# A change to a kernel

A Trainium2 kernel in Tile. Each change is traced through the code before it is run; then its result is given, and at the end why.

## The inputs

From the reference program:

~~~python
D_MODEL = 2048
BATCH = 1
SEQ = 256
DEPTH = 2
EPS = 1e-6
D_MIX = D_MODEL
GDN_HEADS = 8
GDN_DK = 128
GDN_DV = 128
GDN_CONV = 4
GDN_CHUNK = 64
MLA_HEADS = 4
MLA_Q_RANK = 448
MLA_KV_RANK = 128
MLA_NOPE = 128
MLA_ROPE = 64
MLA_DV = 128
MLA_BLOCK = 128
ROPE_THETA = 10000.0
SWA_HEADS = 8
SWA_KV_HEADS = 2
SWA_DH = 64
SWA_WINDOW = 128
D_FF = 5632
FFN_CONV = 3
GDN_QK = GDN_HEADS * GDN_DK
GDN_V = GDN_HEADS * GDN_DV
MLA_OUT = MLA_HEADS * MLA_DV
SWA_OUT = SWA_HEADS * SWA_DH
SWA_KV = SWA_KV_HEADS * SWA_DH
IN_SIZES = (GDN_QK, GDN_QK, GDN_V, GDN_V, GDN_HEADS, GDN_HEADS,
            MLA_Q_RANK, MLA_KV_RANK, MLA_ROPE,
            SWA_OUT, SWA_KV, SWA_KV)
D_IN = int(sum(IN_SIZES))
IN_SPLITS = tuple(int(s) for s in np.cumsum(IN_SIZES)[:-1])
N_MOD = 6
kernel_name = 'hybrid_gdn_mla_swa_parallel_heads'
~~~

The reference program's inputs, by name, type and shape:

~~~text
x: float32 [1, 256, 2048]
c: float32 [1, 2048]
positions: int32 [1, 256]
ada_w: float32 [2, 2048, 12288]
ada_b: float32 [2, 12288]
mix_pre_norm: float32 [2, 2048]
mix_post_norm: float32 [2, 2048]
w_in: float32 [2, 2048, 5520]
w_out: float32 [2, 2048, 2048]
gdn_conv: float32 [2, 4, 3072]
gdn_a_log: float32 [2, 8]
gdn_dt_bias: float32 [2, 8]
gdn_norm: float32 [2, 128]
mla_q_norm: float32 [2, 448]
mla_w_uq: float32 [2, 448, 768]
mla_kv_norm: float32 [2, 128]
mla_w_ukv: float32 [2, 128, 1024]
swa_sinks: float32 [2, 8]
ffn_pre_norm: float32 [2, 2048]
ffn_post_norm: float32 [2, 2048]
ffn_w_up: float32 [2, 2048, 11264]
ffn_conv: float32 [2, 3, 11264]
ffn_conv_b: float32 [2, 11264]
ffn_w_down: float32 [2, 5632, 2048]
~~~

## The kernel

This version passes the check below. Parts that the changes do not touch are left out, as marked.

~~~python
import math
import numpy as np
import concourse.bacc as bacc
import concourse.bass as bass
import concourse.tile as tile
from concourse import mybir
from concourse.bass_utils import run_bass_kernel_spmd
F32 = mybir.dt.float32
F32R = mybir.dt.float32r
I32 = mybir.dt.int32
AF = mybir.ActivationFunctionType
ALU = mybir.AluOpType
D = 2048
S = 256
KT = D // 128
# ... lines 16 to 21 left out
HW = 258
ADA_MIX = 160
# ... lines 24 to 29 stand in the diff
T_Q = 9
# ... lines 31 to 86 left out
class Lane:
    def __init__(self, g=None, ready=0.0):
        self.g = g
        self.ready = ready
        self.slack = 0.0
class Paced:
    def __init__(self, kern, eng, name):
        self.kern = kern
        self.eng = eng
        self.name = name
    def __getattr__(self, op):
        f = getattr(self.eng, op)
# ... lines 99 to 102 left out
class PacedPool:
    def __init__(self, kern, pool, bufs):
        self.kern = kern
        self.pool = pool
        self.bufs = bufs
    def tile(self, shape, dt, tag, name, bufs=None):
        t = self.pool.tile(shape, dt, tag=tag, name=name, **({} if bufs is None else dict(bufs=bufs)))
        self.kern.slot(tag, bufs or self.bufs, t)
        return t
# ... lines 112 to 118 left out
class Kern:
    def __init__(self, tc, io, out, depth):
        self.tc = tc
        self.nc = PacedCore(self, tc.nc)
        self.t = dict(pe=0.0, dve=0.0, act=0.0, pool=0.0, dma=0.0)
        self.main = self.lane = Lane()
# ... lines 125 to 130 stand in the diff
        self.gens = []
# ... lines 132 to 140 left out
    def region(ap):
# ... lines 142 to 153 stand in the diff
        self.notes += 1
        out = k["out"] if "out" in k else a[0]
        ops = [(x, True) for x in (out, k.get("accum_out")) if x is not None]
        ops += [(x, False) for x in list(a) + list(k.values()) if hasattr(x, "ap") and x is not out and x is not k.get("accum_out")]
        n = 1
        for d in out.shape[1:]:
            n *= d
# ... lines 161 to 167 stand in the diff
        else:
            ap = sum(hasattr(k.get(x), "ap") for x in ("scalar", "scale", "bias"))
            if eng == "pe":
                w = a[1] if len(a) > 1 else k["lhsT"]
                c = n / 2400 + 0.003 if w.dtype == F32R else 0.02 if w.shape[0] <= 32 else 0.015 + n * 0.0018
            elif eng == "dve":
                c = 0.068 + n / 960 + 0.062 * ap
            elif eng == "act":
                c = 0.05 + n * 0.00085 + 0.13 * (ap > 0) + 0.07 * (ap > 1)
# ... lines 177 to 191 stand in the diff
            i = min(range(len(s)), key=lambda i: last(s[i]))
# ... lines 193 to 199 stand in the diff
        return len(self.widx) - 1
    def add_a(self, l, ft, hf, fin=None):
        self.stream.append(("a", l, ft, hf, fin))
    def add_f(self, fn):
        self.stream.append(("f", fn))
    def emit_dma(self, upto):
        nc = self.nc
        while self.n_dma <= min(upto, len(self.stream) - 1):
# ... lines 208 to 211 left out
            raw = self.raw_p.tile([128, 1024], F32, tag="raw", name="raw")
# ... lines 213 to 219 stand in the diff
                _, l, ft, hf, _ = it
# ... lines 221 to 223 left out
    def emit_conv(self, upto):
        nc = self.nc
        while self.n_conv <= min(upto, len(self.stream) - 1):
            self.emit_dma(self.n_conv + self.raw_bufs - 1)
            it = self.stream[self.n_conv]
            lane = self.lane
            self.lane = Lane()
            if it[0] == "f":
                self.n_conv += 1
                it[1]()
                self.lane = lane
                continue
            raw = self.raws.pop(self.n_conv)
            if it[0] == "w":
                n = it[2] * 128
                hi = self.hl_p.tile([128, 1024], F32R, tag="hi", name="hi")
                lo = self.hl_p.tile([128, 1024], F32R, tag="lo", name="lo")
# ... lines 241 to 244 left out
            else:
                _, l, ft, hf, fin = it
# ... lines 247 to 254 left out
            self.lane = lane
            self.n_conv += 1
    def emit_conv_w(self, w, look):
        def at(w):
            return self.widx[w] if w < len(self.widx) else len(self.stream) - 1
        self.emit_conv(at(w + min(look, LOOK_MIN)))
        while self.n_conv <= at(w + look) and self.t["dve"] < self.t["pe"] + AHEAD:
            self.emit_conv(self.n_conv)
    def cs(self, name):
# ... lines 264 to 270 left out
    def tmp(self, w=256):
        if w > 256:
            return self.tmp_p.tile([128, 384], F32, tag="w", name="w", bufs=3)[:, :w]
        return self.tmp_p.tile([128, 256], F32, tag="t", name="t")[:, :w]
    def col(self, w=2):
        return self.col_p.tile([128, 8], F32, tag="c", name="c")[:, :w]
# ... lines 277 to 282 stand in the diff
    def small(self, tag, dt=F32):
        return self.mix_p.tile([128, 256], dt, tag=tag, name=tag)
# ... lines 285 to 297 stand in the diff
    def after(self, n, g):
        for _ in range(n):
            yield
        yield from g
    def tick(self):
        n = self.notes
        for lane in list(self.gens):
            if lane.ready > self.t["pe"] + lane.slack:
                continue
            self.lane = lane
            try:
                lane.slack = next(lane.g) or 0.0
            except StopIteration:
                self.gens.remove(lane)
        self.lane = self.main
        return self.notes > n
    def wait_tick(self):
        if not self.tick():
            ts = [t for t in (lane.ready - lane.slack for lane in self.gens) if t > self.t["pe"]]
            if ts:
                self.t["pe"] = min(ts)
    def flush(self):
        while self.gens:
            self.wait_tick()
    def run_until(self, cond):
        for _ in range(2000):
            if cond():
# ... lines 325 to 330 stand in the diff
        t = self.st["done"].get(key)
        if t is None:
            return False
        self.lane.ready = max(self.lane.ready, t)
        return t <= self.t["pe"]
    def ss_cols(self, ps, sqs):
        nc = self.nc
        one = self.cs("ones")[:, 0:1]
# ... lines 339 to 342 left out
    def diag_cols(self, col):
        dg = self.tmp()
        for T in range(2):
            sl = slice(T * 128, (T + 1) * 128)
            self.nc.vector.tensor_scalar(out=dg[:, sl], in0=self.cs("ident"), scalar1=col[:, T:T + 1], scalar2=None, op0=ALU.mult)
        return dg
    def bcast_diag(self, ps, dg):
        self.nc.tensor.matmul(ps, lhsT=self.cs("ones"), rhs=dg, start=True, stop=True)
# ... lines 351 to 440 left out
        ps = self.sd(2)
# ... lines 442 to 449 left out
    def pre_rs_b(self):
        ps = self.sd(256)
        self.bcast_cols(ps, self.rsc)
        self.nc.scalar.copy(out=self.rs, in_=ps)
    def post(self, l, sub, m, x, nxt):
# ... lines 455 to 460 left out
        ps = self.sd(256)
        self.bcast_cols(ps, c)
        def step(i):
# ... lines 464 to 466 left out
            if 0 <= k < KT:
# ... lines 468 to 471 left out
                elif k % 4 == 3:
                    nc.sync.dma_start(out=self.out[:, k - 3:k + 1, :], in_=x[:, k - 3:k + 1, :])
            k = i - 2
            if nxt is not None and 0 <= k < KT:
                nc.vector.scalar_tensor_tensor(out=self.hl[:, k, :256], in0=x[:, k, :], scalar=self.acol[:, k:k + 1],
# ... lines 477 to 483 stand in the diff
        pss = [self.mm() for _ in ids[:-1]] + [self.sd(HW)]
        n = 0
        for kg in range(4):
            while n < 4 * kg + 6:
                step(n)
                n += 1
            def fn(cv):
                for k in range(4):
                    kk = 4 * kg + k
                    for i in range(N_FIRST):
                        j = 4 * (i % 2) + k
                        self.mm3(pss[i], cv[i // 2][0][:, j, :], cv[i // 2][1][:, j, :], self.hh[:, kk, :], self.hl[:, kk, :],
# ... lines 496 to 502 stand in the diff
        self.pre_rs_a()
    def h_tile(self, f, epi, after=None):
        w = 256 if self.normed else HW
        ps = self.mm(w)
        for i, c in enumerate(f[1:]):
            k0 = 16 - 8 * (len(f) - 1 - i)
            def fn(cv):
                for k in range(8):
                    kk = k0 + k
                    self.mm3(ps, cv[0][0][:, k, :], cv[0][1][:, k, :], self.hh[:, kk, :w], self.hl[:, kk, :w],
                             i == 0 and k == 0, kk == 15)
            self.piece([c], fn)
# ... lines 515 to 521 stand in the diff
        self.h_tile(ids[0], epi, self.pre_rs_b)
        for f in ids[1:]:
            self.h_tile(f, epi)
    def split_products(self, ids):
        nc = self.nc
        for t, c in ids:
            ps = self.mm(256)
            def fn(cv):
                for k in range(8):
                    self.mm3(ps, cv[0][0][:, k, :], cv[0][1][:, k, :], self.hh[:, k, :256], self.hl[:, k, :256], k == 0, k == 7)
            self.piece([c], fn)
# ... lines 533 to 538 left out
            self.spawn(self.copy_gen(ps, p, slice(0, 16) if t == T_AB else slice(0, 128)))
            self.tick()
# ... lines 541 to 548 stand in the diff
            else:
# ... lines 550 to 555 left out
    def ev_gen(self, ps, out, r=slice(0, 128), t=None):
# ... lines 557 to 561 left out
    def conv_gen(self, ps, u, y, taps, n, bias=0.0, t=None):
# ... lines 563 to 573 left out
    def mix_layer(self, l, step):
# ... lines 575 to 577 left out
        st = self.st = {}
# ... lines 579 to 582 left out
        st["gc"] = self.col_p.tile([128, 2, 8], F32, tag="gc", name="gc", bufs=1)
        st["beta"] = self.col_p.tile([128, 2, 8], F32, tag="beta", name="beta", bufs=1)
        st["bp"] = self.col_p.tile([128, 8, 2], F32, tag="bp", name="bp", bufs=1)
        st["irk"] = self.col_p.tile([128, 8, 2], F32, tag="irk", name="irk", bufs=1)
        st["ssq"] = self.col_p.tile([128, 8, 2], F32, tag="ssq", name="ssq", bufs=1)
        st["sink8"] = self.col_p.tile([128, 8], F32, tag="sink8", name="sink8", bufs=1)
        st["swkv"] = self.big_p.tile([128, 512], F32, tag="swkv", name="swkv")
# ... lines 590 to 595 stand in the diff
                return self.epi_ab(ps)
            elif t < T_Q:
                return self.epi_k(t - T_K, ps)
            elif t < T_V:
                return self.epi_q(t - T_Q, ps)
            elif t < T_SK:
                return self.epi_v(t - T_V, ps)
            elif t == T_SK:
                return self.epi_sq(ps, st["swkv"][:, 0:256])
            elif t == T_SV:
                return self.epi_sv(ps)
            elif t < T_CQ:
                i = t - T_SQ
                return self.epi_sq(ps, None, i)
            elif t < T_CKV:
                return self.epi_cq(t - T_CQ, ps)
            elif t == T_CKV:
                return self.epi_ckv(ps)
            return self.epi_z(t - T_Z, ps)
# ... lines 615 to 617 left out
        if l == 0:
# ... lines 619 to 621 left out
            for f in ids[:T_Z]:
                self.h_tile(f, epi)
# ... lines 624 to 633 left out
        for f in ids[:N_UQ]:
            self.h_tile(f, epi)
        self.uq(l)
        st["att"] = self.big_p.tile([128, 5, 384], F32, tag="B0", name="att")
        for i in range(2):
            self.spawn(self.chain([self.swa_gen(l, t, i) for t in range(i, 4, 2)]))
        self.ukv(l)
        for i in range(2):
            self.spawn(self.chain([self.mla_gen(l, h, i) for h in range(i, 4, 2)]))
        for f in ids[N_UQ:]:
            self.h_tile(f, epi)
        self.run_until(lambda: all(("g", h) in st["done"] for h in range(8)))
# ... lines 646 to 651 left out
        for hf in range(2):
            for ct in range(16):
                ps = self.mm(256)
                def fn(cv):
                    for k in range(8):
                        self.mm3(ps, cv[0][0][:, k, :], cv[0][1][:, k, :], *self.mix[8 * hf + k], k == 0, k == 7)
                self.piece([self.out_ids[l][hf][ct]], fn)
                self.spawn(self.m_gen(m, ct, ps, hf == 0, hf == 1))
# ... lines 660 to 662 left out
    def m_gen(self, m, ct, ps, first, last):
# ... lines 664 to 669 stand in the diff
            nc.vector.tensor_tensor(out=m[:, ct, :], in0=m[:, ct, :], in1=ps, op=ALU.add)
        if last:
# ... lines 672 to 674 left out
            else:
                self.last_sq = self.tmp()
                nc.vector.tensor_tensor(out=self.last_sq, in0=m[:, ct, :], in1=m[:, ct, :], op=ALU.mult)
    def epi_ab(self, ps):
        nc = self.nc
# ... lines 680 to 685 stand in the diff
        for T in range(2):
            nc.tensor.transpose(pt[:, T * 16:(T + 1) * 16], u[:16, T * 128:(T + 1) * 128], self.cs("ident")[:16, :16])
        w = self.tmp().rearrange("p (i t n) -> p i t n", t=2, n=8)
# ... lines 689 to 712 left out
        V.scalar_tensor_tensor(out=st["gc"], in0=lg, scalar=-1.0, in1=t5[:, 0:1, :].to_broadcast([128, 2, 8]),
# ... lines 714 to 719 stand in the diff
        nc = self.nc
        st = self.st
        g = self.tmp(384)
        nc.vector.tensor_scalar(out=g[:, 0:256], in0=self.cs("rle"), scalar1=st["gc"][:, 0, h:h + 1], scalar2=None, op0=ALU.mult)
        nc.vector.tensor_scalar(out=g[:, 256:384], in0=self.cs("rle")[:, 0:128], scalar1=st["gc"][:, 1, h:h + 1], scalar2=None,
                                op0=ALU.mult)
        yield
        ps = self.sd(384)
        nc.tensor.matmul(ps[:, 0:256], lhsT=self.cs("lgt"), rhs=g[:, 0:256], start=True, stop=False)
        nc.tensor.matmul(ps[:, 128:256], lhsT=self.cs("ones"), rhs=g[:, 256:384], start=False, stop=True)
        nc.tensor.matmul(ps[:, 256:384], lhsT=self.cs("lgt"), rhs=g[:, 256:384], start=True, stop=True)
# ... lines 731 to 733 left out
        for o in (0, 256):
            nc.vector.tensor_tensor(out=E[:, o:o + 128], in0=E[:, o:o + 128], in1=self.cs("rle")[:, 0:128], op=ALU.mult)
        self.mark("E", h)
    def epi_k(self, h, ps):
# ... lines 738 to 745 stand in the diff
        yield
        while not self.has("E", h):
            yield
        ps = self.sd()
# ... lines 750 to 755 stand in the diff
        nc.vector.reciprocal(bp, sse)
# ... lines 757 to 763 left out
        self.mark("N", h)
        if all(("N", i) in st["done"] for i in range(8)):
            self.spawn(self.base_gen())
    def base_gen(self):
        nc = self.nc
        st = self.st
# ... lines 770 to 788 left out
        for _ in range(4):
# ... lines 790 to 808 left out
        nc.gpsimd.dma_start(out=st["E"][:, 3072:4096], in_=self.dx)
# ... lines 810 to 815 stand in the diff
            self.spawn(self.chain([self.solve_gen(h) for h in range(i, 8, 3)]))
    def epi_q(self, h, ps):
# ... lines 818 to 823 stand in the diff
        nc.scalar.activation(out=qs, in_=qs, func=AF.Silu)
        nc.scalar.activation(out=sq, in_=qs, func=AF.Square)
        yield
        while not self.has("N", h):
            yield
        ks = st["k"][h]
        ps = self.sd()
# ... lines 831 to 836 stand in the diff
        for T, sl in ((0, slice(0, 256)), (1, slice(256, 384))):
            nc.vector.scalar_tensor_tensor(out=E[:, sl], in0=ps[:, sl], scalar=st["bp"][:, h, T:T + 1], in1=E[:, sl],
                                           op0=ALU.mult, op1=ALU.mult)
        self.mark("P", h)
    def epi_v(self, h, ps):
# ... lines 842 to 854 stand in the diff
                                 scale=st["irk"][:, h, T:T + 1])
        st["v"][h] = V
        self.mark("V", h)
    def solve_gen(self, h):
        nc = self.nc
        st = self.st
        mm = nc.tensor.matmul
# ... lines 862 to 865 left out
        ps = self.sd(64)
        t = self.col_p.tile([128, 64], F32, tag="t32", name="t32", bufs=3)
# ... lines 868 to 875 left out
        ps = self.sd(128)
# ... lines 877 to 891 left out
        while not (self.has("V", h) and self.has("P", h)):
# ... lines 893 to 895 left out
        for T in range(2):
            v = V[:, T * 128:T * 128 + 128]
            if T:
                ps = self.sd(128)
# ... lines 900 to 902 left out
            ps = self.sd(128)
# ... lines 904 to 906 left out
            ps = self.sd(128)
# ... lines 908 to 910 left out
            ps = self.sd(128)
# ... lines 912 to 917 stand in the diff
        mm(ps[:, 128:256], lhsT=P[:, 256:384], rhs=V[:, 128:256], start=False, stop=True)
        ss = self.col()
        o = self.tmp()
# ... lines 921 to 932 left out
        yield
# ... lines 934 to 939 stand in the diff
    def epi_z(self, h, ps):
# ... lines 941 to 949 stand in the diff
            nc.scalar.activation(out=u, in_=u, func=AF.Silu, bias=b)
        yield
        while not self.has("o", h):
            yield
# ... lines 954 to 967 stand in the diff
        w = self.vc(self.l, "qnorm")[r, i:i + 1]
        hi, lo = st["cq"][r, 0, i, :], st["cq"][r, 1, i, :]
        nc.scalar.activation(out=hi, in_=u[r], func=AF.Copy, scale=w)
        sq = self.tmp()
# ... lines 972 to 974 left out
        ps = self.sd(2)
        self.ss_cols(ps, [(sq, r)])
# ... lines 977 to 982 stand in the diff
# ... lines 983 to 987 left out
        ps = self.sd(512)
        pm = self.cs("perm")
# ... lines 990 to 995 stand in the diff
# ... lines 996 to 998 left out
        t = self.tmp()
# ... lines 1000 to 1002 left out
    def epi_ckv(self, ps):
# ... lines 1004 to 1009 stand in the diff
# ... lines 1010 to 1015 left out
        ps = self.sd(256)
# ... lines 1017 to 1022 left out
# ... lines 1023 to 1028 stand in the diff
        cq = st["cq"]
        for c in range(3):
            pss = [self.mm(256) for _ in range(2)]
            def fn(cv):
                for i in range(2):
                    for k in range(4):
                        r = slice(0, 64) if k == 3 else slice(0, 128)
                        self.mm3(pss[i], cv[0][0][r, 4 * i + k, :], cv[0][1][r, 4 * i + k, :], cq[r, 0, k, :], cq[r, 1, k, :],
                                 k == 0, k == 3)
            self.piece([self.uq_ids[l][c]], fn)
            self.spawn(self.uq_gen(c, pss))
            self.tick()
# ... lines 1041 to 1046 stand in the diff
                self.nc.scalar.copy(out=q, in_=pss[i])
        else:
            self.rope(st["rope"][:, 0, :], st["rope"][:, 1, :], pss[0], pss[1])
            self.mark("uq")
        yield
    def ukv(self, l):
        nc = self.nc
        st = self.st
# ... lines 1055 to 1057 left out
        def fn(cv):
            wh, wl = cv[0]
            mm = nc.tensor.matmul
            for h in range(4):
                ps = self.mm(256)
# ... lines 1063 to 1068 stand in the diff
                vh = wh[:, 4:8, :].rearrange("p a b -> p (a b)")
# ... lines 1070 to 1074 left out
        self.piece([self.ukv_ids[l]], fn)
        self.tick()
    def attend_gen(self, zs, ms, scales, extra):
# ... lines 1078 to 1080 left out
        for i in range(n):
# ... lines 1082 to 1088 left out
            nms.append(nm)
        yield
        ds = []
        for i in range(n):
# ... lines 1093 to 1096 left out
            ss.append(s)
# ... lines 1098 to 1109 left out
    def p_transpose(self, P, PT):
        nc = self.nc
        ps = self.sd(384)
        for i in range(3):
            sl = slice(i * 128, i * 128 + 128)
            nc.tensor.transpose(ps[:, sl], P[:, sl], self.cs("ident"))
        nc.scalar.copy(out=PT, in_=ps)
    def mla_gen(self, l, h, wk):
        nc = self.nc
        st = self.st
# ... lines 1120 to 1122 left out
        ps = self.sd(384)
# ... lines 1124 to 1130 left out
        z = st["att"][:, 4, :] if wk == 0 else self.tmp(384)
        m = self.col()
        mc = self.cs("maskc")
# ... lines 1134 to 1136 left out
        yield from self.attend_gen([z], [m], st["cqss"][:, 4, :], None)
# ... lines 1138 to 1140 left out
        ps = self.sd(256)
        nc.tensor.matmul(ps, lhsT=V[:, 0, h * 128:h * 128 + 128], rhs=PT[:, 0:256], start=True, stop=False)
        nc.tensor.matmul(ps[:, 128:256], lhsT=V[:, 1, h * 128:h * 128 + 128], rhs=PT[:, 256:384], start=False, stop=True)
# ... lines 1144 to 1161 stand in the diff
        q, k, V = st["sq", t], st["swkv"][:, 0:256], st["swkv"][:, 256:512]
        zs = PTs = [st["att"][:, 2 * wk + i, :] for i in range(2)]
        for i in range(2):
            nc.scalar.mul(zs[i], self.cs("negd"), 8.0 * 2.0 ** -(t + 4 * i + 1))
        yield
        ms = []
        for i in range(2):
            h = t + 4 * i
            r = slice(64 * i, 64 * i + 64)
            ps = self.sd(384)
# ... lines 1172 to 1178 left out
            ms.append(m)
        yield from self.attend_gen(zs, ms, None, [self.rows[:, l, 16 + t + 4 * i:17 + t + 4 * i] for i in range(2)])
# ... lines 1181 to 1183 left out
        ps = self.sd(256)
# ... lines 1185 to 1189 left out
        yield from self.split_gen(12 + t, ps, self.mix, False)
        yield
    def ffn_layer(self, l, step):
# ... lines 1193 to 1199 left out
        def epi(t, ps):
            f, up = t // 2, t % 2
            yield
            y = ys[:, t % 8, :]
            ch = f + N_FF * up
            yield from self.conv_gen(ps, us[t // 4 % 2][:, t % 4, :], y, self.vc(l, "fconv")[:, ch * 3:ch * 3 + 3], 3, self.vc(l, "fb")[:, ch:ch + 1])
            if not up:
                nc.scalar.activation(out=y, in_=y, func=AF.Gelu_apprx_tanh)
                hold[f] = y
            else:
                nc.vector.tensor_tensor(out=y, in0=y, in1=hold.pop(f), op=ALU.mult)
                yield
                yield from self.split_gen(f, y, act)
        ids = self.up_ids[l]
        for gi, (f0, f1) in enumerate(FF_GROUPS):
# ... lines 1215 to 1220 left out
            for ct in range(16):
                ps = self.mm(256)
                for i, c in enumerate(self.down_ids[l][gi][ct]):
                    n = min(8, f1 - f0 - 8 * i)
                    def fn(cv):
# ... lines 1226 to 1235 left out
    def build_stream(self):
        io = self.io
        L = self.L
# ... lines 1239 to 1272 left out
        for l in range(L):
# ... lines 1274 to 1307 left out
            for hf in range(2):
                o = []
                for ct in range(16):
                    if l == 0 and pos[0] >= 160:
                        plan[0] = 0.0
                    o.append(add(io["w_out"][l, ct, hf]))
                outs.append(o)
# ... lines 1315 to 1321 left out
            for gi, (f0, f1) in enumerate(FF_GROUPS):
                if gi == 0:
                    self.up_first[l] = [self.add_w(src[c]) for c in range(2 * N_FIRST)]
                for t in range(2 * f0 if gi else N_FIRST, 2 * f1):
                    ids.append([t, add(src[2 * t]), add(src[2 * t + 1])])
                d = []
                for ct in range(16):
                    if pos[0] >= 192 * (l + 1) + ADA_FFN:
                        plan[0] = 0.0
                    d.append([add(io["down"][l, ct, :, k:min(k + 8, f1), :]) for k in range(f0, f1, 8)])
                downs.append(d)
# ... lines 1333 to 1335 left out
    def run(self):
        tc = self.tc
        nc = self.nc
        from contextlib import ExitStack
        with ExitStack() as es:
            en = es.enter_context
# ... lines 1342 to 1351 stand in the diff
            self.ps_s = PacedPool(self, en(tc.tile_pool(name="pss", bufs=4, space=bass.MemoryType.PSUM)), 4)
# ... lines 1353 to 1357 left out
            self.hl = const.tile([128, KT, HW], F32R, name="hl")
# ... lines 1359 to 1361 left out
            self.pw = const.tile([128, 16], F32, name="pw")
# ... lines 1363 to 1389 left out
def in_perm():
    gq, gk, gv, gz, ga, gb = 0, 1024, 2048, 3072, 4096, 4104
    cq, ckv, kr = 4112, 4560, 4688
# ... lines 1393 to 1417 left out
def col_chunks(w, firsts):
    L, _, n = w.shape
# ... lines 1420 to 1429 left out
def layout(inp):
    a = {n: np.asarray(v) for n, v in inp.items()}
    L = a["w_in"].shape[0]
# ... lines 1433 to 1484 left out
~~~

## The check

Each version is built for the chip and then run in the instruction-level simulator with its race detector on. The run must end, and the outputs must be finite and agree with the reference within bounds. A version can fail by a data race, a semaphore race, a deadlock, NaN or inf, wrong values, a read of memory that it has not written, or a refusal by the build. The simulator fills memory that was never written with NaN and refuses most reads of bytes that still belong to an earlier tile. Tile gives a tile its slot at its first write; tiles of one tag take their slots in the order in which the code first writes them, while other ready work may be reordered; a deadlock over slots is found when the kernel is built. The race detector takes semaphore waits and drains, with what follows from them, as order. Queue order serves between TensorE's matmuls and transposes, except in the row-tile case below; on another engine it does not order a compute instruction's write after an earlier compute instruction's read, whatever the distance. It also counts as data races, when nothing orders them, two engines on one PSUM bank and 32-partition quadrant, reads included; two matmuls from different row tiles of one tiling mode into one bank and quadrant; and two Pool instructions in which different Q7 cores both read or both write the same 16 partitions, the cores being counted from each operand's start partition. A wait on an engine's compute instruction covers its earlier compute instructions. Most reads of SBUF or PSUM bytes last written under another tensor's name are refused, padding included.

## Change 1, to the kernel above

~~~diff
--- before.py
+++ after.py
@@ -24,6 +24,9 @@
 ADA_FFN = 104
 LOOK_MIN = 1
 AHEAD = 6.0
+N_TMP = 16
+KEEP = 2
+KEEP_SOLVE = 3
 SOFT = 1.5
 T_AB = 0
 T_K = 1
@@ -125,6 +128,9 @@
         self.notes = 0
         self.regs = {}
         self.slots = {}
+        self.free = N_TMP - KEEP
+        self.taken = [0, 0]
+        self.main_live = 0
         self.io = io
         self.out = out
         self.L = depth
@@ -142,12 +148,17 @@
         st = ap.ap[0][0]
         p0, lo = (ap.offset // st, ap.offset % st) if st else (0, ap.offset)
         return lo, lo + 1 + sum(s * (n - 1) for s, n in ap.ap[1:]), p0, p0 + ap.ap[0][1]
-    def touch(self, ap, write, t):
+    def touch(self, eng, ap, write, t):
         lo, hi, p0, p1 = key = self.region(ap)
         regs = self.regs.setdefault(ap.name, {})
-        for (l, h, a, b), (w, weng, r) in regs.items():
+        for (l, h, a, b), (w, we, r, re) in regs.items():
             if l < hi and lo < h and a < p1 and p0 < b:
-                t = max(t, w, r if write else 0.0)
+                if we != eng:
+                    t = max(t, w + 0.08)
+                elif eng != "pe":
+                    t = max(t, w + 0.04)
+                if write and re != eng:
+                    t = max(t, r + 0.08)
         return t, regs, key
     def note(self, eng, op, a, k):
         lane = self.lane
@@ -161,7 +172,7 @@
         t = self.t[eng] if op != "dma_start" else max(lane.ready, self.t["dma"], self.t["pe"])
         uses = []
         for ap, w in ops:
-            t, regs, key = self.touch(ap, w, t)
+            t, regs, key = self.touch(eng, ap, w, t)
             uses.append((regs, key, w))
         if op == "dma_start":
             end = t + 2.5
@@ -177,15 +188,18 @@
             else:
                 c = 0.65
             self.t[eng] = t + c
-            end = t + c + 0.08
+            end = t + c
         for regs, key, w in uses:
-            pw, pe, pr = regs.get(key, (0.0, eng, 0.0))
-            regs[key] = (end, eng, pr) if w else (pw, pe, max(pr, end))
-        lane.ready = max(lane.ready, end)
+            o = regs.get(key, (0.0, "", 0.0, ""))
+            if w:
+                regs[key] = (end, eng, o[2], o[3])
+            elif end >= o[2]:
+                regs[key] = (o[0], o[1], end, eng)
+        lane.ready = max(lane.ready, end + 0.08)
     def slot(self, tag, bufs, tile):
         s = self.slots.setdefault(tag, [])
         def last(name):
-            return max([0.0] + [max(w, r) for w, _, r in self.regs.get(name, {}).values()])
+            return max([0.0] + [max(w, r) for w, _, r, _ in self.regs.get(name, {}).values()])
         name = tile.name
         t = 0.0
         if len(s) >= bufs:
@@ -193,7 +207,7 @@
             t = last(s[i])
             self.regs.pop(s.pop(i), None)
         s.append(name)
-        self.regs[name] = {(0, 1 << 30, 0, 128): (t, "", t)}
+        self.regs[name] = {(0, 1 << 30, 0, 128): (t, "", t, "")}
     def add_w(self, ap):
         self.widx.append(len(self.stream))
         self.stream.append(("w", ap, ap.shape[1]))
@@ -213,7 +227,7 @@
             n = it[2] if it[0] == "w" else 8
             r = self.regs[raw.name]
             self.t["dma"] = max(self.t["dma"], r[0, 1 << 30, 0, 128][0]) + n * 0.183
-            r[0, 1 << 30, 0, 128] = (self.t["dma"] + 2.0, "", 0.0)
+            r[0, 1 << 30, 0, 128] = (self.t["dma"] + 2.0, "", 0.0, "")
             if it[0] == "w":
                 nc.sync.dma_start(out=raw[:, :n * 128].rearrange("p (k f) -> p k f", f=128), in_=it[1])
             else:
@@ -277,6 +291,9 @@
     def sd(self, w=512):
         return self.ps_s.tile([128, 512], F32, tag="sd", name="sd")[:, :w]
     def mm(self, w=HW):
+        while self.main_live >= 4:
+            self.wait_tick()
+        self.main_live += 1
         return self.ps_m.tile([128, 512], F32, tag="mm", name="mm")[:, :w]
     def big(self, tag, w=4096, dt=F32):
         return self.big_p.tile([128, w], dt, tag=tag, name=tag)
@@ -285,13 +302,20 @@
     def rpow(self, out, in_, e):
         n = in_.shape[1]
         self.nc.gpsimd.tensor_tensor(out=out, in0=in_, in1=self.pw[:, e * 8:e * 8 + n], op=ALU.pow)
+    def main_done(self, ps):
+        if not ps.name.startswith("sd"):
+            self.main_live -= 1
     def mm3(self, ps, wh, wl, hh, hl, start, stop):
         mm = self.nc.tensor.matmul
         mm(ps, wh, hh, start=start, stop=False)
         mm(ps, wh, hl, start=False, stop=False)
         mm(ps, wl, hh, start=False, stop=stop)
-    def spawn(self, g):
-        self.gens.append(Lane(g, self.lane.ready))
+    def spawn(self, g, turn=False):
+        lane = Lane(g, self.lane.ready)
+        if turn:
+            lane.turn = self.taken[1]
+            self.taken[1] += 1
+        self.gens.append(lane)
     def chain(self, gens):
         for g in gens:
             yield from g
@@ -325,6 +349,13 @@
                 return
             self.wait_tick()
         raise RuntimeError("stuck")
+    def take(self, n):
+        while self.taken[0] != self.lane.turn or self.free - n < KEEP_SOLVE:
+            yield
+        self.taken[0] += 1
+        self.free -= n
+    def give(self, n):
+        self.free += n
     def mark(self, *key):
         self.st["done"][key] = self.lane.ready
     def has(self, *key):
@@ -477,7 +508,7 @@
                                                in1=self.hh.bitcast(F32)[:, k, :256], op0=ALU.mult, op1=ALU.subtract)
                 self.acc_sq(x[:, k, :], k == 0)
         return step
-    def piece(self, cs, fn, look=4):
+    def piece(self, cs, fn, look=3):
         self.emit_conv_w(cs[-1], max(look - (len(cs) - 1), 0))
         fn([self.conv.pop(self.widx[c]) for c in cs])
     def h_first(self, ids, cs, epi, step):
@@ -496,7 +527,7 @@
                                  kk == 0, kk == 15)
             self.piece(cs[2 * kg:2 * kg + 2], fn)
         for i, f in enumerate(ids):
-            self.spawn(self.after(i, epi(f, pss[i])))
+            self.spawn(self.after(i, epi(f, pss[i])), True)
         if self.store_x:
             self.nc.gpsimd.dma_start(out=self.dxs, in_=self.x)
             self.store_x = False
@@ -515,7 +546,7 @@
             if i == 0 and after is not None:
                 after()
             if i == len(f) - 2:
-                self.spawn(epi(f[0], ps))
+                self.spawn(epi(f[0], ps), True)
             self.tick()
     def h_all(self, first, ids, epi, step):
         self.h_first(list(range(N_FIRST)), first, epi, step)
@@ -541,8 +572,10 @@
     def copy_gen(self, ps, p, r):
         yield
         self.nc.scalar.copy(out=p[r], in_=ps[r])
+        self.main_done(ps)
     def ev(self, ps, out, r=slice(0, 128), t=None):
         nc = self.nc
+        self.main_done(ps)
         if self.normed:
             if t in self.part:
                 nc.vector.tensor_tensor(out=out[r], in0=ps[r, :256], in1=self.part.pop(t)[r], op=ALU.add)
@@ -590,6 +623,7 @@
         st["k"] = {}
         st["v"] = {}
         st["done"] = {}
+        self.taken = [0, 0]
         self.l = l
         def epi(t, ps):
             if t == T_AB:
@@ -664,6 +698,7 @@
         nc = self.nc
         if not (last and ct == 15):
             yield
+        self.main_done(ps)
         if first:
             nc.scalar.copy(out=m[:, ct, :], in_=ps)
         else:
@@ -680,6 +715,7 @@
         st = self.st
         l = self.l
         yield
+        yield from self.take(2)
         u = self.tmp()
         yield from self.ev_gen(ps, u, slice(0, 16), T_AB)
         pt = self.sd(32)
@@ -714,6 +750,7 @@
                                op0=ALU.mult, op1=ALU.mult)
         V.tensor_scalar(out=eb, in0=eb, scalar1=1.0, scalar2=None, op0=ALU.add)
         V.reciprocal(st["beta"], eb)
+        self.give(2)
         for i in range(2):
             self.spawn(self.chain([self.decay_gen(h) for h in range(i, 8, 2)]))
     def decay_gen(self, h):
@@ -738,8 +775,10 @@
         nc = self.nc
         st = self.st
         yield
+        yield from self.take(2)
         y = self.tmp()
         yield from self.conv_gen(ps, self.tmp(), y, self.vc(self.l, "gconv")[:, (8 + h) * 4:(8 + h) * 4 + 4], 4, t=T_K + h)
+        self.give(1)
         ks = st["k"][h] = self.small(f"mh{h}")
         nc.scalar.activation(out=ks, in_=y, func=AF.Silu)
         nc.scalar.activation(out=y, in_=ks, func=AF.Square)
@@ -750,6 +789,7 @@
         nc.tensor.matmul(ps[:, 0:256], lhsT=ks[:, 0:128], rhs=ks, start=True, stop=True)
         nc.tensor.matmul(ps[:, 256:384], lhsT=ks[:, 128:256], rhs=ks[:, 128:256], start=True, stop=True)
         self.ss_cols(ps[:, 384:386], [(y, slice(0, 128))])
+        self.give(1)
         sse = self.col()
         nc.vector.tensor_scalar(out=sse, in0=ps[:, 384:386], scalar1=EPS, scalar2=None, op0=ALU.add)
         bp = st["bp"][:, h, :]
@@ -810,6 +850,7 @@
         nc.gpsimd.dma_start(out=st["NT"][:, 3072:4096], in_=self.dxt)
         st["X"] = X
         st["XT"] = XT
+        self.mark("base")
         for _ in range(4):
             yield
         for i in range(3):
@@ -818,6 +859,7 @@
         nc = self.nc
         st = self.st
         yield
+        yield from self.take(2)
         qs = self.tmp()
         yield from self.conv_gen(ps, self.tmp(), qs, self.vc(self.l, "gconv")[:, h * 4:h * 4 + 4], 4, t=T_Q + h)
         sq = self.tmp()
@@ -831,6 +873,7 @@
         nc.tensor.matmul(ps[:, 0:256], lhsT=ks[:, 0:128], rhs=qs, start=True, stop=True)
         nc.tensor.matmul(ps[:, 256:384], lhsT=ks[:, 128:256], rhs=qs[:, 128:256], start=True, stop=True)
         self.ss_cols(ps[:, 384:386], [(sq, slice(0, 128))])
+        self.give(2)
         nc.vector.tensor_scalar(out=st["ssq"][:, h, :], in0=ps[:, 384:386], scalar1=EPS, scalar2=128.0 * EPS,
                                 op0=ALU.add, op1=ALU.mult)
         E = st["E"][:, h * 384:(h + 1) * 384]
@@ -842,13 +885,16 @@
         nc = self.nc
         st = self.st
         yield
+        yield from self.take(2)
         vs = self.tmp()
         yield from self.conv_gen(ps, self.tmp(), vs, self.vc(self.l, "gconv")[:, (16 + h) * 4:(16 + h) * 4 + 4], 4, t=T_V + h)
+        self.give(1)
         nc.scalar.activation(out=vs, in_=vs, func=AF.Silu)
         yield
         ps = self.sd(256)
         for T in range(2):
             nc.tensor.transpose(ps[:, T * 128:(T + 1) * 128], vs[:, T * 128:(T + 1) * 128], self.cs("ident"))
+        self.give(1)
         V = self.small(f"ml{h}")
         for T in range(2):
             nc.scalar.activation(out=V[:, T * 128:(T + 1) * 128], in_=ps[:, T * 128:(T + 1) * 128], func=AF.Copy,
@@ -912,6 +958,9 @@
             mm(ps[b], lhsT=XT[b, T, :], rhs=v[b], start=True, stop=True, tile_position=(64, 64))
             nc.scalar.copy(out=v[b], in_=ps[b])
             yield
+        while self.free < 1:
+            yield
+        self.free -= 1
         ps = self.sd(256)
         mm(ps[:, 0:128], lhsT=P[:, 0:128], rhs=V[:, 0:128], start=True, stop=True)
         mm(ps[:, 128:256], lhsT=P[:, 128:256], rhs=V[:, 0:128], start=True, stop=False)
@@ -934,6 +983,7 @@
         ps = self.sd(256)
         for T in range(2):
             nc.tensor.transpose(ps[:, T * 128:(T + 1) * 128], o[:, T * 128:(T + 1) * 128], self.cs("ident"))
+        self.give(1)
         nc.scalar.activation(out=P[:, 0:256], in_=ps, func=AF.Copy, scale=self.vc(self.l, "gnorm"))
         self.mark("o", h)
         yield
@@ -941,9 +991,11 @@
         nc = self.nc
         st = self.st
         yield
+        yield from self.take(1)
         u = self.tmp()
         if self.normed:
             nc.scalar.activation(out=u, in_=ps[:, :256], func=AF.Silu)
+            self.main_done(ps)
         else:
             b = self.ev(ps, u)
             yield
@@ -954,14 +1006,18 @@
         nc.vector.tensor_tensor(out=u, in0=u, in1=st["E"][:, h * 384:h * 384 + 256], op=ALU.mult)
         yield
         yield from self.split_gen(h, u, self.mix)
+        self.give(1)
         self.mark("g", h)
     def epi_cq(self, i, ps):
         nc = self.nc
         st = self.st
         yield
+        while ("base",) not in st["done"] or (i and "cq" not in st):
+            yield
         if i == 0:
             st["cq"] = self.big_p.tile([128, 2, 4, 256], F32R, tag="B0", name="cq")
             st["cqss"] = self.col_p.tile([128, 5, 2], F32, tag="cqss", name="cqss", bufs=1)
+        yield from self.take(2)
         u = self.tmp()
         yield from self.ev_gen(ps, u)
         r = slice(0, 64) if i == 3 else slice(0, 128)
@@ -977,6 +1033,7 @@
         c = st["cqss"]
         nc.vector.tensor_copy(c[:, i, :], ps)
         if i < 3:
+            self.give(2)
             return
         yield
         nc.vector.tensor_tensor(out=c[:, 0:2, :], in0=c[:, 0:2, :], in1=c[:, 2:4, :], op=ALU.add)
@@ -990,6 +1047,7 @@
         nc.tensor.matmul(ps[:, 0:256], lhsT=pm[64:128, 0:128], rhs=u[64:128], start=True, stop=True)
         nc.tensor.matmul(ps[:, 256:512], lhsT=pm[64:128, 128:256], rhs=u[64:128], start=True, stop=True)
         self.rope(st["rope"][:, 2, :], st["rope"][:, 3, :], ps[:, 0:256], ps[:, 256:512])
+        self.give(2)
     def rope(self, o1, o2, x1, x2):
         V = self.nc.vector
         t = self.tmp()
@@ -1004,6 +1062,7 @@
         nc = self.nc
         st = self.st
         yield
+        yield from self.take(2)
         u = self.tmp()
         yield from self.ev_gen(ps, u)
         sq = self.tmp()
@@ -1023,6 +1082,7 @@
         yield
         nc.vector.tensor_tensor(out=lo, in0=u, in1=hi.bitcast(F32), op=ALU.subtract)
         st["ckv"] = (hi, lo)
+        self.give(2)
     def uq(self, l):
         st = self.st
         self.run_until(lambda: "rope" in st)
@@ -1041,6 +1101,8 @@
         self.run_until(lambda: ("uq",) in st["done"])
     def uq_gen(self, c, pss):
         st = self.st
+        self.main_done(pss[0])
+        self.main_done(pss[1])
         if c < 2:
             for i in range(2):
                 q = st["qn", 2 * c + i] = self.small(f"mh{8 + 2 * c + i}")
@@ -1063,6 +1125,7 @@
                 self.mm3(ps, wh[:, h, :], wl[:, h, :], hi, lo, True, True)
                 k = st["kn", h] = self.small(f"ml{8 + h}")
                 nc.scalar.copy(out=k, in_=ps)
+                self.main_done(ps)
             for T in range(2):
                 sl = slice(T * 128, T * 128 + 128)
                 ps = self.sd(512)
@@ -1144,18 +1207,21 @@
         yield from self.split_gen(8 + h, ps, self.mix, False)
     def epi_sq(self, ps, out, i=None):
         yield
+        yield from self.take(0)
         if out is None:
             out = self.st["sq", i] = self.small(f"mh{12 + i}")
         yield from self.ev_gen(ps, out)
     def epi_sv(self, ps):
         nc = self.nc
         yield
+        yield from self.take(1)
         u = self.tmp()
         yield from self.ev_gen(ps, u)
         ps = self.sd(256)
         for T in range(2):
             nc.tensor.transpose(ps[:, T * 128:(T + 1) * 128], u[:, T * 128:(T + 1) * 128], self.cs("ident"))
         nc.scalar.copy(out=self.st["swkv"][:, 256:512], in_=ps)
+        self.give(1)
     def swa_gen(self, l, t, wk):
         nc = self.nc
         st = self.st
@@ -1342,10 +1408,10 @@
             const = en(tc.tile_pool(name="const", bufs=1))
             self.raw_bufs = 4
             self.raw_p = PacedPool(self, en(tc.tile_pool(name="raw", bufs=self.raw_bufs)), self.raw_bufs)
-            self.hl_p = PacedPool(self, en(tc.tile_pool(name="hl", bufs=5)), 5)
+            self.hl_p = PacedPool(self, en(tc.tile_pool(name="hl", bufs=4)), 4)
             self.big_p = PacedPool(self, en(tc.tile_pool(name="big", bufs=1)), 1)
             self.mix_p = PacedPool(self, en(tc.tile_pool(name="mix", bufs=1)), 1)
-            self.tmp_p = PacedPool(self, en(tc.tile_pool(name="tmp", bufs=8)), 8)
+            self.tmp_p = PacedPool(self, en(tc.tile_pool(name="tmp", bufs=N_TMP)), N_TMP)
             self.col_p = PacedPool(self, en(tc.tile_pool(name="col", bufs=16)), 16)
             dram = en(tc.tile_pool(name="dram", bufs=1, space=bass.MemoryType.DRAM))
             self.ps_m = PacedPool(self, en(tc.tile_pool(name="psm", bufs=4, space=bass.MemoryType.PSUM)), 4)
~~~

### Trace

1. Hunks in order.
- Constants `N_TMP = 16`, `KEEP = 2`, `KEEP_SOLVE = 3`; counters `free = 14`, `taken`, `main_live`.
- `touch`, `note`, `slot`, `emit_dma`: the Python time model gets an engine argument and 4-tuples; no instruction changes.
- `mm`: blocks in `wait_tick` while `main_live >= 4` (tag "mm", 4 PSUM banks); `main_done` decrements.
- `spawn(turn)`, `take`, `give`: an ordered credit scheme for tag "t".
- `piece`: look 4 to 3. `h_first`, `h_tile`: epilogues spawned with a turn.
- `copy_gen`, `ev`, `m_gen`, `epi_z`, `uq_gen`, `ukv`: `main_done`.
- `mix_layer`: `taken = [0, 0]`.
- Every mix epilogue: `take`/`give`; `base_gen` marks "base"; `epi_cq` waits for it; `solve_gen` takes one credit outside `take`.
- Pools: "hl" 5 to 4 bufs, "tmp" 8 to 16.

2. SBUF space, per partition. "hi" and "lo" are [128, 1024] F32R, 4096 B each; one slot fewer per tag frees 8192 B. Tag "t" is [128, 256] F32, 1024 B; 8 more slots add 8192 B. Tag "w" keeps `bufs=3`. The net change is 0 B, provided the left-out lines put no other default-bufs tag in `tmp_p`.

3. Time model. All writers of `regs` that are printed now store 4-tuples: `note`, `slot`, `emit_dma`; `touch` and `last` unpack four. `r[0, 1 << 30, 0, 128][0]` still indexes the write time. In `note`, a read with `end < o[2]` leaves the existing entry alone, and the default has `o[2] = 0.0`, so a new key is always stored. Only emission order follows from this; Tile generates the semaphores from the traced accesses. No engine instruction is added or removed, so there are no new operands.

4. "hl" slots. Can more than 4 "hi" tiles be converted ahead of their readers? One chunk: `emit_conv_w(c, 3)` converts up to `at(c + 3)`, so c..c+3 are live, 4 tiles. In `h_first`, `cs` has 2 chunks: look = 3 − 1 = 2, w = `cs[-1]`, so w−1..w+2, again 4. Chunks before those were popped and their matmuls emitted in earlier `piece` calls. The bound equals bufs.

5. `main_live` balance. Each `mm()` needs one `main_done`.
- `h_tile`, `h_first`: through `ev`, or the `normed` branch of `epi_z`; the `sd(HW)` tile is skipped by name. `ev_gen` and `conv_gen` bodies are left out, so one `ev` call per tile is not visible.
- `split_products`: `copy_gen`. Out projection: `m_gen`. `uq`: two per `c`, in `uq_gen`. `ukv`: inline, h = 0..3 gives +1, −1 each.
- Down projection: lines 1226 to 1235 are left out.
`h_first` takes `len(ids) − 1` banks at once and needs that number at most 4; the pool of 4 held them before. `mm()` is called only from main code among the printed lines, so `wait_tick` does not re-enter a generator. If enough counts leaked, `while self.main_live >= 4` has no bound and tracing would never end.

6. Turns. Does every lane spawned with a turn advance `taken[0]`? In the mix layer all ten epilogues call `take` once: ab 2, k 2, q 2, v 2, sq 0 (both uses), sv 1, cq 2, ckv 2, z 1. FFN `epi` gets turns and calls no `take`, so `taken[1]` runs ahead; `self.taken = [0, 0]` in `mix_layer` resets both before the next layer's spawns. Lanes without a turn (`decay_gen`, `base_gen`, `solve_gen`, attention) never call `take`, so the missing `turn` attribute is not read. `self.lane` is set by `tick` before each `next`, and `after` forwards with `yield from`, so `self.lane.turn` is the right lane.

7. Credit balance. ab 2/2, k 2/1+1, q 2/2, v 2/1+1, z 1/1, cq 2/2 on both exits, ckv 2/2, sv 1/1, solve 1/1. `free` returns to 14. `take(n)` passes while `free − n >= 3`, so takers hold at most 11.

8. Can a holder wait for a later turn? Order by constants: T_AB 0, k 1..8, q 9..16, then v, SK, SV, SQ, CQ, CKV, z.
- ab: 14→12→14, then spawns decay; "E" needs only "w" tiles and "sd".
- k0: 14→12, gives 1, holds 1 until "E". If all eight stalled, k7 enters with 7 held: free 7, 7 − 2 = 5 ≥ 3.
- q h holds 2 until "N" h, marked by k h, an earlier turn that needs only "E".
- v waits for no mark. All "N" spawn `base_gen`, which marks "base" without credit.
- cq i waits for "base" before its `take`; later turns queue behind it, holding at most "mm" banks. `mm()` then ticks, and `base_gen` proceeds as a lane. cq0 sets `st["cq"]` before its take, which releases `i and "cq" not in st`.
- z h holds 1 until "o" h. All eight: free 14→6, z7 check 7 − 1 = 6 ≥ 3. `solve_gen` needs `free >= 1`, "V" and "P", all from earlier turns; three chains fit in the reserve of 3.
With layer 0's order partly left out (619 to 633), the printed order shows no cycle.

9. `wait_tick` progress. If nothing is emitted it moves `t["pe"]` to the smallest later `ready − slack`; `has` raises the waiting lane's `ready` to the mark time, so that lane is reached. Lanes spinning in `take` have `ready` already passed and retry each tick. `run_until` allows 2000 ticks, well above a few dozen generators with a few yields each.

10. Real slots of tag "t", 16. Credited tiles: at most 14 with the solver. Uncredited, among the printed lines: `rope`'s two `t`, `diag_cols`' `dg`, `last_sq`. In `epi_q` three `tmp()` calls stand against 2 credits: `qs`, the conv scratch, then `sq`, created after `conv_gen` returns, when the scratch has had its last read emitted. Two are live. In `epi_cq` i = 3, `u`'s last read is emitted before `rope`'s tiles are made, and `rope` is called as a plain function and cannot yield. A new tile's first write therefore finds a tile whose accessors were all emitted earlier.

11. `main_done` before the read. `ev`, `m_gen` and `uq_gen` decrement first, but as plain code emit their printed read before any yield, and the next `mm()` runs only after the tick. The un-normed branch of `ev` is left out. Tile holds the new matmul until the old tile's release, which depends on all accessors; so TensorE never shares the bank with the reader, the collision the Trainium skill "PSUM — Partial Sum Buffer" describes for two engines on one bank and quadrant.

12. Reads whose order rests on emission. `epi_v` reads `st["irk"]` with no mark; turns now force every k `take` before any v `take`, but k h may still wait on "E". Between them lie eight q takes: five q's hold 10, and the sixth needs 14 − 10 − 2 = 2 < 3, so q5 needs a q give, hence some "N". That is not all eight, yet eight q tiles of matmuls precede v0, and decay needs two chains of four short steps. `swa_gen` reads `st["sq", t]`: `uq` waits for "rope" from cq3, whose turn follows every sq take, and several ticks pass after. `ukv` on `st["ckv"]` rests on lines 1055 to 1057, left out. Tag "B0": "cq" is now created only after "base", then "att" after "uq", which narrows the slot conflict.

13. Weighing. No certain fault appears in the printed lines: space is neutral, counters balance, waits point to earlier turns. Possible faults, in order: an endless spin in `mm()` or a slot deadlock from left-out paths, then a read of `irk` emitted before its write. The riskiest new access is the fourth live "hi"/"lo" tile in a pool of 4, closed by `def piece(self, cs, fn, look=3)` with `at(w + look)`. The version is forecast to pass.

Verdict before the run: it passes the check (chance of passing: 62 in 100).

### Result

The version passed the check.

## Why change 1 passed

A near version deadlocked:

~~~text
DeadlockException: Deadlock detected!
Tile t_1755 (needed by I-1756, InstTensorTensor from kernel.py::101) is waiting for a slot of tag 't' (without tag= or offset=, a tile's tag is its name) of pool 'tmp' (bufs=8); all of that tag's slots are held by t_1494, t_1537, t_1590, t_1630, t_1631, t_1668, t_1669, t_1712.
Tile raw_1764 (needed by I-1765, InstDMACopy from kernel.py::226) is waiting for a slot of tag 'raw' (without tag= or offset=, a tile's tag is its name) of pool 'raw' (bufs=4); all of that tag's slots are held by raw_1672, raw_1675, raw_1715, raw_1758.
[cut]
~~~

From that version to this one (the hunks that bear on the fault; 23 others are left out):

~~~diff
--- before.py
+++ after.py
@@ -25,4 +25,7 @@
 LOOK_MIN = 1
 AHEAD = 6.0
+N_TMP = 16
+KEEP = 2
+KEEP_SOLVE = 3
 SOFT = 1.5
 T_AB = 0
@@ -126,4 +129,7 @@
         self.regs = {}
         self.slots = {}
+        self.free = N_TMP - KEEP
+        self.taken = [0, 0]
+        self.main_live = 0
         self.io = io
         self.out = out
@@ -299,6 +311,10 @@
         mm(ps, wh, hl, start=False, stop=False)
         mm(ps, wl, hh, start=False, stop=stop)
-    def spawn(self, g):
-        self.gens.append(Lane(g, self.lane.ready))
+    def spawn(self, g, turn=False):
+        lane = Lane(g, self.lane.ready)
+        if turn:
+            lane.turn = self.taken[1]
+            self.taken[1] += 1
+        self.gens.append(lane)
     def chain(self, gens):
         for g in gens:
@@ -334,4 +350,11 @@
             self.wait_tick()
         raise RuntimeError("stuck")
+    def take(self, n):
+        while self.taken[0] != self.lane.turn or self.free - n < KEEP_SOLVE:
+            yield
+        self.taken[0] += 1
+        self.free -= n
+    def give(self, n):
+        self.free += n
     def mark(self, *key):
         self.st["done"][key] = self.lane.ready
@@ -747,6 +776,8 @@
         st = self.st
         yield
+        yield from self.take(2)
         y = self.tmp()
         yield from self.conv_gen(ps, self.tmp(), y, self.vc(self.l, "gconv")[:, (8 + h) * 4:(8 + h) * 4 + 4], 4, t=T_K + h)
+        self.give(1)
         ks = st["k"][h] = self.small(f"mh{h}")
         nc.scalar.activation(out=ks, in_=y, func=AF.Silu)
@@ -759,4 +790,5 @@
         nc.tensor.matmul(ps[:, 256:384], lhsT=ks[:, 128:256], rhs=ks[:, 128:256], start=True, stop=True)
         self.ss_cols(ps[:, 384:386], [(y, slice(0, 128))])
+        self.give(1)
         sse = self.col()
         nc.vector.tensor_scalar(out=sse, in0=ps[:, 384:386], scalar1=EPS, scalar2=None, op0=ALU.add)
@@ -827,4 +860,5 @@
         st = self.st
         yield
+        yield from self.take(2)
         qs = self.tmp()
         yield from self.conv_gen(ps, self.tmp(), qs, self.vc(self.l, "gconv")[:, h * 4:h * 4 + 4], 4, t=T_Q + h)
@@ -840,4 +874,5 @@
         nc.tensor.matmul(ps[:, 256:384], lhsT=ks[:, 128:256], rhs=qs[:, 128:256], start=True, stop=True)
         self.ss_cols(ps[:, 384:386], [(sq, slice(0, 128))])
+        self.give(2)
         nc.vector.tensor_scalar(out=st["ssq"][:, h, :], in0=ps[:, 384:386], scalar1=EPS, scalar2=128.0 * EPS,
                                 op0=ALU.add, op1=ALU.mult)
@@ -921,4 +959,7 @@
             nc.scalar.copy(out=v[b], in_=ps[b])
             yield
+        while self.free < 1:
+            yield
+        self.free -= 1
         ps = self.sd(256)
         mm(ps[:, 0:128], lhsT=P[:, 0:128], rhs=V[:, 0:128], start=True, stop=True)
@@ -943,4 +984,5 @@
         for T in range(2):
             nc.tensor.transpose(ps[:, T * 128:(T + 1) * 128], o[:, T * 128:(T + 1) * 128], self.cs("ident"))
+        self.give(1)
         nc.scalar.activation(out=P[:, 0:256], in_=ps, func=AF.Copy, scale=self.vc(self.l, "gnorm"))
         self.mark("o", h)
@@ -950,7 +992,9 @@
         st = self.st
         yield
+        yield from self.take(1)
         u = self.tmp()
         if self.normed:
             nc.scalar.activation(out=u, in_=ps[:, :256], func=AF.Silu)
+            self.main_done(ps)
         else:
             b = self.ev(ps, u)
@@ -963,4 +1007,5 @@
         yield
         yield from self.split_gen(h, u, self.mix)
+        self.give(1)
         self.mark("g", h)
     def epi_cq(self, i, ps):
@@ -1351,8 +1409,8 @@
             self.raw_bufs = 4
             self.raw_p = PacedPool(self, en(tc.tile_pool(name="raw", bufs=self.raw_bufs)), self.raw_bufs)
-            self.hl_p = PacedPool(self, en(tc.tile_pool(name="hl", bufs=5)), 5)
+            self.hl_p = PacedPool(self, en(tc.tile_pool(name="hl", bufs=4)), 4)
             self.big_p = PacedPool(self, en(tc.tile_pool(name="big", bufs=1)), 1)
             self.mix_p = PacedPool(self, en(tc.tile_pool(name="mix", bufs=1)), 1)
-            self.tmp_p = PacedPool(self, en(tc.tile_pool(name="tmp", bufs=8)), 8)
+            self.tmp_p = PacedPool(self, en(tc.tile_pool(name="tmp", bufs=N_TMP)), N_TMP)
             self.col_p = PacedPool(self, en(tc.tile_pool(name="col", bufs=16)), 16)
             dram = en(tc.tile_pool(name="dram", bufs=1, space=bass.MemoryType.DRAM))
~~~

The weak point is the slot count of tag "t". The rule comes from the check and the message, not from the Trainium skill: a tile takes a slot at its first write, and the build reports a deadlock when no holder can release one first.

The near version has the new `touch`/`note` timing, `bufs=8` and no count. Its message shows `t_1755` waiting while eight tiles hold the tag. The holders' generators are not named. They are likely epilogues parked across a yield: `epi_k` keeps `y` until `has("E", h)`, and `epi_q` keeps `qs` and `sq` until `has("N", h)`. Four parked q heads fill 8 slots. The `raw_1764` wait is likely a consequence. The first passing kernel had the same 8 slots and no count; likely only the emission order of its older timing protected it.

Here `bufs=N_TMP` gives 16 slots and `self.free = N_TMP - KEEP` gives 14 credits. The line `while self.taken[0] != self.lane.turn or self.free - n < KEEP_SOLVE` stops `take` at 11 held, so a sixth q head waits in Python (14 − 10 − 2 = 2 < 3). Three credits remain for the three `solve_gen` chains that parked `epi_z` lanes depend on, and 2 slots for uncounted tiles. Whether 16 slots suffice without credits: not run.

On a chip. No chip run of this version is shown, and a pass in the simulator leaves that open.

The trace in hindsight. Steps 8 and 10 decided it; 14, 11, 5, 6 and 14 + 2 = 16 recount correctly. Step 13 named the fourth "hi"/"lo" tile as riskiest, while the near version's message points to tag "t". Step 3's "Only emission order follows" is true, yet that order is likely what exhausted 8 slots. Steps 2, 5, 8, 10, 11 and 12 rested on left-out lines; steps 9 and 12 guessed at timing. The pass settles, for this build, the space, the `main_live` balance and the slot counts. The unmarked `st["irk"]` read also stands in the first passing kernel and was not met here.

To carry over. When a change alters how interleaved generators are paced at trace time, count for each pool tag the tiles held across a waiting yield in the worst case and compare with `bufs`. Check also that the lanes being waited on can still get a slot.
